# A change to a kernel

A Trainium2 kernel in raw Bass. Each change is traced through the code before it is run; then its result is given, and at the end why.

## The inputs

From the reference program:

~~~python
D_MODEL = 1024
BATCH = 1
SEQ = 512
DEPTH = 1
DEC_BATCH = 8
DEC_SEQ = 8
PAST_LEN = 1024
PAGE_SIZE = 128
N_ATT_HEADS = 16
ATT_HEAD_DIM = 64
N_KV_HEADS = 4
GQA = N_ATT_HEADS // N_KV_HEADS
ATT_WIDTH = N_ATT_HEADS * ATT_HEAD_DIM
KV_WIDTH = 2 * N_KV_HEADS * ATT_HEAD_DIM
BLK = 64
N_SEL = 16
WINDOW = 512
N_BRANCH = 3
Q_BLOCK = 128
N_BUCKETS = 32
MAX_DISTANCE = 128
SSD_HEADS = 16
SSD_HEAD_DIM = 64
SSD_INNER = SSD_HEADS * SSD_HEAD_DIM
SSD_GROUPS = 2
SSD_STATE = 128
CONV_W = 4
CONV_DIM = SSD_INNER + 2 * SSD_GROUPS * SSD_STATE
CHUNK = 128
D_MIX = ATT_WIDTH + SSD_INNER
D_FF = 2816
IN_SPLITS = (ATT_WIDTH, KV_WIDTH, KV_WIDTH, KV_WIDTH, N_BRANCH * N_ATT_HEADS, SSD_INNER, CONV_DIM, SSD_HEADS)
D_IN = ATT_WIDTH + 3 * KV_WIDTH + N_BRANCH * N_ATT_HEADS + SSD_INNER + CONV_DIM + SSD_HEADS
EPS = 1e-6
kernel_name = 'hymba_nsa_ssd_macaron_step'
~~~

The reference program's inputs, by name, type and shape:

~~~text
x_prompt: float32 [1, 512, 1024]
x_sample: float32 [8, 8, 1024]
cache_cmp_kv: float32 [1, 80, 128, 4, 2, 64]
cache_slc_kv: float32 [1, 80, 128, 4, 2, 64]
cache_win_kv: float32 [1, 8, 512, 4, 2, 64]
state_ssm: float32 [1, 8, 16, 64, 128]
state_conv: float32 [1, 8, 3, 1536]
page_table: int32 [8, 8]
rel_table: float32 [32, 16]
ffn1_pre: float32 [1, 1024]
ffn1_post: float32 [1, 1024]
ffn1_w_in: float32 [1, 1024, 5632]
ffn1_w_out: float32 [1, 2816, 1024]
mix_pre: float32 [1, 1024]
mix_post: float32 [1, 1024]
w_in: float32 [1, 1024, 5184]
w_out: float32 [1, 2048, 1024]
att_out_norm: float32 [1, 1024]
cmp_pe: float32 [1, 64, 2, 64]
w_cmp: float32 [1, 64, 2, 64, 64]
conv_w: float32 [1, 4, 1536]
conv_b: float32 [1, 1536]
dt_bias: float32 [1, 16]
a_log: float32 [1, 16]
d_skip: float32 [1, 16]
ssd_norm: float32 [1, 1024]
ffn2_pre: float32 [1, 1024]
ffn2_post: float32 [1, 1024]
ffn2_w_in: float32 [1, 1024, 5632]
ffn2_w_out: float32 [1, 2816, 1024]
~~~

## The kernel

This version passes the check below. Parts that the changes do not touch are left out, as marked.

~~~python
from contextlib import ExitStack
import numpy as np
import concourse.bass as bass
from concourse import mybir
F32 = mybir.dt.float32
I32 = mybir.dt.int32
F32R = mybir.dt.float32r
ALU = mybir.AluOpType
ACT = mybir.ActivationFunctionType
AXX = mybir.AxisListType.X
D_MODEL, SEQ, DEC_BATCH, DEC_SEQ, PAST_LEN, PAGE = 1024, 512, 8, 8, 1024, 128
N_HEADS, HD, N_KV, GQA = 16, 64, 4, 4
# ... lines 13 to 15 left out
SSD_INNER, CONV_DIM, D_MIX, D_FF, N_BRANCH = 1024, 1536, 2048, 2816, 3
# ... lines 17 to 20 left out
P = 128
NS = DEC_BATCH * DEC_SEQ
T = SEQ + NS
TILES = [(i * P, P) for i in range(SEQ // P)] + [(SEQ, NS)]
KD = D_MODEL // P
KF = D_FF // P
KC_XBC = CONV_DIM // P
PAGES = PAST_LEN // PAGE
# ... lines 29 to 66 left out
    block = (2 * (order % PAGES) + order // PAGES).astype(np.float32)
# ... lines 68 to 82 left out
class Chain:
    def __init__(self, eng, sem):
        self.eng, self.sem, self.n, self.base, self.per = eng, sem, 0, None, 0
    def link(self, ins):
        self.n += 1
        ins.then_inc(self.sem, 1)
        self.eng.wait_ge(self.sem, self.n if self.base is None else self.base + self.n)
# ... lines 90 to 97 left out
def build(nc, io, out):
    with ExitStack() as ctx:
# ... lines 100 to 119 left out
        rstd, sacc, sqr = norm_rows[:, 0, :], norm_rows[:, 1, :], norm_rows[:, 2:4, :]
# ... lines 121 to 130 left out
        def part(name, o, *dims, dt=F32):
            v = nc.alloc_sbuf_tensor_at(name, [P] + list(dims), dt, offset=arena_at + 4 * o)
            return v[tuple([slice(None)] * (len(dims) + 1))]
        PS = ctx.enter_context(nc.psum_tensor("PS", [P, 8, 512], F32))
        def at(o, *dims):
            n = int(np.prod(dims))
            assert o + n <= AW, (o, n)
            v = arena[:, o:o + n]
            if len(dims) == 1:
                return v
            names = "abcd"[:len(dims)]
            return v.rearrange("p (" + " ".join(names) + ") -> p " + " ".join(names),
                               **{c: d for c, d in zip(names[1:], dims[1:])})
# ... lines 144 to 154 left out
        class Pages:
            def __init__(self):
# ... lines 157 to 160 left out
                self.s_t, self.s_k, self.s_added, self.s_vc, self.s_ck, self.s_cross = (sem("cp_" + n) for n in ("t", "k", "added", "vc", "ck", "cross"))
# ... lines 162 to 192 left out
            def keep_values(self, dve, bank):
                dve.wait_ge(self.s_t, 1)
                dve.tensor_copy(vc_all[:, :, :].rearrange("n a (h e) -> n h a e", h=N_KV),
                                PS[0:ALL_PAGES, bank, :].rearrange("n (h a e) -> n h a e", h=N_KV, a=2)).then_inc(self.s_vc, 1)
        def setup(nrm, pages, x, ex):
# ... lines 198 to 235 left out
            ld_t, ld_s, ld_g, ld_x, s_mm, s_cv, s_bias, s_xt, s_g, s_scr, s_tab, s_fr = (
# ... lines 237 to 240 left out
            with nc.Block() as block:
# ... lines 242 to 260 left out
                def _(act):
# ... lines 262 to 285 left out
                    for c in range(2):
                        act.wait_ge(s_w[c], 64)
                        for q in range(4):
                            act.copy(weights(1 - c, c, q), weights(c, c, q)).then_inc(s_wc, 1)
                    act.wait_ge(s_xt, 10)
                    act.wait_ge(s_scr, 48)
                    for k in range(KD):
                        nrm.square(act, k)
# ... lines 294 to 297 left out
                    act.wait_ge(s_ch, 1)
                    act.mul(small[:, 2, :], small[:, 2, :], -1.0).then_inc(s_ch, 1)
                    act.wait_ge(s_ch, 2)
                    nrm.take_root(act)
# ... lines 302 to 308 stand in the diff
                        nrm.add(pool, k)
                @block.tensor
                def _(pe):
                    pe.wait_ge(s_cv, 3)
# ... lines 313 to 318 left out
                    m.then_inc(s_mm, 1)
# ... lines 320 to 327 left out
                    m.then_inc(s_mm, 1)
# ... lines 329 to 331 left out
                    for i, (t0, n) in enumerate(TILES):
                        for q in range(2):
# ... lines 334 to 340 left out
                            m.then_inc(s_mm, 1)
# ... lines 342 to 345 left out
                    pe.transpose(PS[:, 7, 64:124], gnat[0:60, 1, :], ident[0:60, 0:60]).then_inc(s_mm, 1)
# ... lines 347 to 366 left out
                def _(dve):
# ... lines 368 to 372 left out
                    dve.tensor_tensor(tab2[0:33, 1, :], tabl[0:33, :], tab2.bitcast(F32)[0:33, 0, :], ALU.subtract).then_inc(s_cv, 1)
# ... lines 374 to 376 left out
                    dve.wait_ge(s_mm, 1)
# ... lines 378 to 382 left out
                    dve.wait_ge(s_mm, 2)
# ... lines 384 to 393 left out
                    for i, (t0, n) in enumerate(TILES):
                        for q in range(2):
                            dve.wait_ge(s_mm, 3 + u)
# ... lines 397 to 399 left out
                    dve.wait_ge(s_mm, 13)
# ... lines 401 to 419 left out
                            if c == 0:
                                dve.wait_ge(ld_p[u % 4], 32 * EIGHT)
                            pages_set_out(u, c)
                    dve.wait_ge(s_out_of, 16)
# ... lines 424 to 430 stand in the diff
                n = int(np.prod(dims))
                if o is None:
                    assert n <= 3 * T
                    high = nc.alloc_sbuf_tensor_at(name + "_h", [P] + list(dims), F32R, offset=rows_at + 4 * T)
                    self.h = high[tuple([slice(None)] * (len(dims) + 1))]
                else:
                    self.h = part(name + "_h", o, *dims, dt=F32R)
                self.l = part(name + "_l", o + n if low is None else low, *dims, dt=F32R)
                self.h_f32 = self.h.bitcast(F32)
        HALF = T // 2
        def both(bank):
            return PS[:, bank:bank + 2, 0:HALF]
        def cut(row):
            return row.rearrange("p (a n) -> p a n", a=2)
        def product(pe, bank, w, wk, x, xk, start, stop):
            passes = [(w.h, x.h), (w.h, x.l), (w.l, x.h)]
            for j, (a, b) in enumerate(passes):
                for half in range(2):
                    m = pe.matmul(PS[:, bank + half, 0:HALF], a[:, wk, :], b[:, xk, half * HALF:(half + 1) * HALF],
                                  start=start and j == 0, stop=stop and j == 2)
            return m
        class Norm:
            def __init__(self, tag, src, own=None):
# ... lines 454 to 456 left out
                self.sq, self.acc, self.tot, self.root = (sem(tag + n) for n in ("_sq", "_acc", "_tot", "_root"))
# ... lines 458 to 487 left out
            def take_root(self, act, bank=6, parts=1):
                act.wait_ge(self.tot, parts)
                if self.floored:
                    act.activation(cut(rstd[:, :]), both(bank), ACT.Ln).then_inc(self.root, 1)
                else:
                    act.activation(cut(rstd[:, :]), both(bank), ACT.Ln, bias=eps_sb[:, 0:1]).then_inc(self.root, 1)
                act.wait_ge(self.root, 1)
                act.activation(rstd[:, :], rstd[:, :], ACT.Exp, scale=-0.5).then_inc(self.root, 1)
        class Tail:
# ... lines 497 to 499 left out
            def scale(self, dve, k):
                if k == 0:
                    dve.wait_ge(self.post.root, 2)
                dve.scalar_tensor_tensor(self.y[:, k, :], self.y[:, k, :], gT[:, 8 * self.gain + k:8 * self.gain + k + 1],
                                         rstd[:, :], ALU.mult, ALU.mult).then_inc(self.s_w, 1)
# ... lines 505 to 514 left out
        A_H = 16128
        A_W = A_H + KF * T
        A_EV = A_W + 7168
        A_RAW = A_EV + 3456
        A_Y = A_W + 6528
        A_XG = A_H + 5696
        A_FIRST = 13824
        A_T2 = 4 * 2304
        assert A_Y == 35328 and A_RAW + 4096 <= AW
        class Operands:
            B11, B21, T3, T1, T2, T4, B22 = range(7)
            def __init__(self, tag):
                self.all = part(f"{tag}_x", 0, 7, 2, KD // 2, HALF, dt=F32R)
                self.all_f32 = self.all.bitcast(F32)
                self.sums = [part(f"{tag}_xs{j}", 2304 * j + 1152, KD // 2, HALF) for j in range(7)]
                self.xg = at(A_XG, KD, T)
            def block(self, j):
                return self.all[:, j, 0, :, :], self.all[:, j, 1, :, :]
            def rows_h(self, k):
                return self.all[:, k // 4:k // 4 + 6:5, 0, k % 4, :]
            def rows_h_f32(self, k):
                return self.all_f32[:, k // 4:k // 4 + 6:5, 0, k % 4, :]
            def rows_l(self, k):
                return self.all[:, k // 4:k // 4 + 6:5, 1, k % 4, :]
            def of(self, k, half):
                return self.all[:, k // 4 + 5 * half, 0, k % 4, :], self.all[:, k // 4 + 5 * half, 1, k % 4, :]
            def quarter(self, low, half):
# ... lines 542 to 548 stand in the diff
                self.wv = w_in.rearrange("(k p) n -> p k n", p=P)
            def load(self, sp, c):
                for side in range(2):
                    sp.dma_start(self.raw[c % 2][side], self.wv[:, :, c * P + side * D_FF:(c + 1) * P + side * D_FF]).then_inc(self.land[c % 2][side], 16)
            def landed(self, eng, c, side):
# ... lines 554 to 567 stand in the diff
            wS = Split(f"{tag}_ws", A_W + 5120, 2, 4, P)
            sums_R = part(f"{tag}_sr", A_W + 2048 + 1024, 2, 4, P)
            sums_S = part(f"{tag}_ss", A_W + 5120 + 1024, 2, 4, P)
            kept = [part(f"{tag}_kept{j}", A_EV + 864 * j, 3, HALF) for j in range(2)]
            part_e = [part(f"{tag}_e{j}", A_EV + 1728 + HALF * j, HALF) for j in range(2)]
            gate = [part(f"{tag}_gate{j}", A_EV + 2304 + T * j, T) for j in range(2)]
            h = part(f"{tag}_h", A_H, KF, T)
            hh, hl = part(f"{tag}_h_h", 0, KF, T, dt=F32R), part(f"{tag}_h_l", A_H, KF, T, dt=F32R)
            hh_f32 = hh.bitcast(F32)
            kp = KF // 2
            out_raw = [part(f"{tag}_out_raw0", A_RAW + 2048, kp, P), part(f"{tag}_out_raw1", A_RAW + 640, kp, P)]
            ow = [Split(f"{tag}_out_w0", None, kp, P, low=A_W), Split(f"{tag}_out_w1", A_W + 2048, kp, P, low=A_W + 5120)]
# ... lines 580 to 587 left out
            last = ahead is None
            ynat = at(9216, 5, D_MODEL)
            s_turn, s_kept, s_floor = sem(tag + "_turn"), sem(tag + "_kept"), sem(tag + "_floor")
            s_xh, s_xl, s_xg, s_sum, s_th, s_tl = (sem(f"{tag}_{n}") for n in ("xh", "xl", "xg", "xsum", "th", "tl"))
            s_hA, s_lA, s_hR, s_lR, s_hB, s_lB, s_hS, s_lS, s_r = (sem(f"{tag}_{n}") for n in ("wha", "wla", "whr", "wlr", "whb", "wlb", "whs", "wls", "wsum"))
            s_mm, s_c1, s_c7, s_c2, s_ga, s_gb, s_e, s_ha, s_hb, s_gr, s_silu, s_prod, s_hh, s_hl = (
# ... lines 594 to 601 stand in the diff
            def load_out(sp, s, m):
                sp.dma_start(out_raw[s], ov[:, s * kp:(s + 1) * kp, bass.ds(m * P, P)]).then_inc(out_land[s], 16)
            with nc.Block() as block:
                @block.sync
                def _(sp):
                    ex.load(sp, 1)
# ... lines 608 to 629 stand in the diff
                        early(sp)
                    with sp.Fori(1, KD) as m:
                        for s in range(2):
# ... lines 633 to 646 left out
                        sp.wait_ge(s_out, 16 * outs[0])
                @block.gpsimd
                def _(pool):
# ... lines 650 to 682 stand in the diff
                        xh, xl = x.block(j)
                        for k in range(KD // 2):
                            for n, (a, b) in enumerate([(wh, xh), (wh, xl), (wl, xh)]):
                                m = pe.matmul(PS[:, bank, 0:HALF], a[:, k, :], b[:, k, :], start=(start and k == 0 and n == 0),
# ... lines 687 to 729 stand in the diff
                    for k, side in ([(k, side) for k in range(KD) for side in range(2)] if tail is not None else
                                    [(k, side) for side in range(2) for k in range(KD)]):
                        if tail is not None and side == 0:
# ... lines 733 to 748 stand in the diff
                            for s in range(2):
                                pe.wait_ge(o_l[s], m + 1)
                                if s == 0 and not (known(m) and m < 2):
                                    pe.wait_ge(o_ev, m - 1)
                                for k in range(kp):
# ... lines 754 to 756 left out
                                    for n, (a, b) in enumerate([(ow[s].h, hh), (ow[s].h, hl), (ow[s].l, hh)]):
                                        for half in range(2):
                                            end = pe.matmul(PS[:, 2 * c + half, 0:HALF], a[:, k, :], b[:, q, half * HALF:(half + 1) * HALF],
                                                            start=(q == 0 and n == 0), stop=(q == KF - 1 and n == 2))
                                end.then_inc(o_mm[s], 1)
                    if last:
                        post_norm.total(pe)
                        for k in range(KD):
                            pe.wait_ge(left.s_res, k + 1)
                            if k == 3:
                                pe.wait_ge(post_norm.root, 2)
# ... lines 768 to 773 left out
                @block.scalar
                def _(act):
                    def scaled(k):
                        act.activation(x.xg[:, k, :], xT[:, k, :], ACT.Copy, scale=gain(k)).then_inc(s_xg, 1)
                    def round_x(n, j):
                        act.wait_ge(s_sum, n)
# ... lines 780 to 798 stand in the diff
                        act.copy(kept[c % 2][:, 0, :], PS[:, 4 * (c % 2), 0:HALF]).then_inc(s_c1, 1)
                    def keep_seventh(c):
                        act.wait_ge(s_mm, done(c, P7))
                        act.copy(kept[c % 2][:, 1, :], PS[:, 4 * (c % 2) + 2, 0:HALF]).then_inc(s_c7, 1)
                    def keep_second(c):
                        act.wait_ge(s_mm, done(c, P6))
                        act.copy(kept[c % 2][:, 2, :], PS[:, 4 * (c % 2), 0:HALF]).then_inc(s_c2, 1)
                    def silu(c):
                        act.wait_ge(s_gr, c + 1)
                        act.activation(gate[c % 2], gate[c % 2], ACT.Silu).then_inc(s_silu, 1)
                    def round_out(s, m):
                        act.wait_ge(out_land[s], (m + 1) * 16)
                        if known(m) and m == 0:
                            if s == 1:
                                act.wait_ge(s_mm, done(LAST, P5))
                        else:
                            act.wait_ge(o_mm[s], m)
                        act.copy(ow[s].h, out_raw[s]).then_inc(o_h[s], 1)
                    def round_h(n):
                        a, b, freed = SPREAD[n]
                        act.wait_ge(s_mm, done(LAST, freed))
# ... lines 820 to 853 stand in the diff
                            round_out(0, 0)
                        keep_seventh(c)
                        if c == LAST:
                            round_h(0)
                        keep_second(c)
                        if c < LAST:
                            round_R(c + 1)
                            round_B(c + 1)
# ... lines 862 to 865 left out
                    silu(LAST)
# ... lines 867 to 876 left out
                    if last:
                        post_norm.take_root(act)
                        for k in range(KD):
# ... lines 880 to 882 left out
                            act.copy(ynat[0:NS, 4, c0:c0 + P], PS[0:NS, b + 1, 0:P]).then_inc(s_kept, 1)
# ... lines 884 to 888 left out
                def _(dve):
                    def rest_of_rows(k):
                        dve.wait_ge(s_xh, k + 1)
                        dve.scalar_tensor_tensor(x.rows_l(k), cut(xT[:, k, :]), gain(k), x.rows_h_f32(k), ALU.mult, ALU.subtract).then_inc(s_xl, 1)
                    def first_x_sums():
                        dve.wait_ge(s_xg, KD)
                        dve.tensor_tensor(x.sums[x.T3], x.quarter(0, 1), x.quarter(1, 1), ALU.subtract).then_inc(s_sum, 1)
                        dve.tensor_tensor(x.sums[x.T1], x.quarter(0, 0), x.quarter(0, 1), ALU.subtract).then_inc(s_sum, 1)
                    def third_x_sum():
                        dve.wait_ge(s_sum, 2)
                        if tail is None:
                            dve.wait_ge(s_mm, 1)
# ... lines 901 to 907 stand in the diff
                        if j == x.T3:
                            dve.wait_ge(s_sum, 3)
                        if j == x.T2:
# ... lines 911 to 939 stand in the diff
                        dve.tensor_tensor(h[:, c, 0:HALF], kept[c % 2][:, 2, :], PS[:, 4 * (c % 2) + 2, 0:HALF], ALU.subtract).then_inc(s_ha, 1)
                    def gate_second_half(c):
# ... lines 942 to 954 stand in the diff
                        if known(m) and m == 0:
                            dve.wait_ge(s_mm, done(LAST, P3 if s else P2))
                        dve.tensor_tensor(ow[s].l, out_raw[s], ow[s].h_f32, ALU.subtract).then_inc(o_l[s], 1)
                    def rest_of_h(n):
                        a, b, freed = SPREAD[n]
# ... lines 960 to 1005 stand in the diff
                        rest_of_B(c)
                        rest_of_S(c)
                        hidden(c - 1)
                        gate_first_half(c)
                        if c < LAST:
                            rest_of_A(c + 1)
                        else:
                            rest_of_out(0, 0)
                        difference(c)
                        if c == LAST:
                            rest_of_h(0)
                        up_second_half(c)
                        if c < LAST:
                            rest_of_R(c + 1)
                    rest_of_h(1)
                    up_first_half(LAST)
                    gate_second_half(LAST)
                    gate_scaled(LAST)
# ... lines 1024 to 1029 left out
                    for m in range(KD):
# ... lines 1031 to 1033 left out
                        if m == 0:
                            dve.tensor_tensor(floor, rstd[:, :], rstd[:, :], ALU.mult).then_inc(s_floor, 1)
# ... lines 1036 to 1038 left out
                        dve.tensor_copy(cut(y[:, m, :]), both(2 * (m % 2))).then_inc(o_ev, 1)
# ... lines 1040 to 1059 left out
        O_END = O_XP + KC_XBC * XP
        O_WCMP = O_Z + 5 * ATT_WIDTH + 5 * 48 + 256 + 5 * 2 * SEQ
# ... lines 1062 to 1091 left out
        def mixer_in(narrow, nrm, tail):
# ... lines 1093 to 1099 left out
            raw = [part(f"mq_raw{s}", -(-O_END // 8) * 8 + s * KD * P, KD, P) for s in range(2)]
# ... lines 1101 to 1122 left out
            s_cv, s_u, s_last, s_lt, s_row = (sem("cv_" + n) for n in ("taps", "silu", "last", "t", "row"))
            NX, NZ = KC_XBC // 2, SSD_INNER // P // 2
            s_dch, s_ach, s_sp = sem("dt_dch"), sem("dt_ach"), sem("dt_l")
            with nc.Block() as block:
                @block.sync
                def _(sp):
# ... lines 1129 to 1153 left out
                    for first, count, col in ((GQA, NX, COL_Z + SSD_INNER), (GQA + NX, NZ, COL_Z)):
                        with sp.Fori(0, count) as i:
                            for s in range(2):
                                sp.wait_ge(s_l[s], i + first)
                                sp.dma_start(raw[s], w_in[:, :, bass.ds(col + (2 * i + s) * P, P)]).then_inc(q_land[s], 16)
# ... lines 1159 to 1174 left out
                def _(pe):
# ... lines 1176 to 1192 left out
                    pe.wait_ge(nrm.root, 2)
# ... lines 1194 to 1255 left out
                def _(act):
                    def round_piece(p):
# ... lines 1258 to 1263 left out
                        act.copy(kvw[p % 2].h, kvr[p % 2] if p else narrow.first).then_inc(s_wh, 1)
                    def round_chunk(s, n, land_sem, value):
# ... lines 1266 to 1268 left out
                        act.copy(q_ws[s].h, raw[s]).then_inc(s_h[s], 1)
# ... lines 1270 to 1272 left out
                    for k in range(KD):
                        act.wait_ge(tail.s_res, k + 1)
# ... lines 1275 to 1279 left out
                    act.copy(rtok[:, 0:4], PS[:, 5, 0:4]).then_inc(s_rtc, 1)
                    act.copy(rtok[0:NS, 4:5], PS[0:NS, 5, 4:5]).then_inc(s_rtc, 1)
# ... lines 1282 to 1287 left out
                    def keep_samples(p, u):
                        act.wait_ge(mm, u + 1)
                        act.activation(nat[0:NS, p // 2, 4, 0:WP], PS[0:NS, u % 4, 0:WP], ACT.Copy, scale=rtok[0:NS, 4:5])
                        act.copy(nat[0:NS, p // 2, 4, WP:2 * WP], PS[64:64 + NS, u % 4, 0:WP]).then_inc(ev, 1)
# ... lines 1292 to 1308 left out
                    def silu(k):
                        act.wait_ge(s_cv, 8 * (k // 2) + 7 + k % 2)
                        act.wait_ge(s_last, 2 * (k // 2) + 2)
                        c = cv[k % 2]
                        act.activation(uT[:, k, 0:SEQ], c[:, 0:SEQ], ACT.Silu)
                        act.activation(uT[:, k, SEQ:T].rearrange("p (b t) -> p b t", t=DEC_SEQ),
                                       c[:, XP_S:XP].rearrange("p (b r) -> p b r", r=XP_RUN)[:, :, 0:DEC_SEQ],
                                       ACT.Silu).then_inc(s_u, 1)
# ... lines 1317 to 1335 left out
                def _(dve):
                    def rest_of_x(k):
                        dve.wait_ge(s_xh, k + 1)
                        dve.scalar_tensor_tensor(xh.l[:, k, :], xT[:, k, :], gain(k), xh.h_f32[:, k, :], ALU.mult, ALU.subtract).then_inc(s_xl, 1)
                    def rest_of_piece(p):
                        dve.wait_ge(s_wh, p + 1)
                        dve.tensor_tensor(kvw[p % 2].l, kvr[p % 2] if p else narrow.first, kvw[p % 2].h_f32, ALU.subtract).then_inc(s_wl, 1)
# ... lines 1343 to 1352 left out
                    dve.wait_ge(tail.s_res, KD)
# ... lines 1354 to 1356 left out
                    dve.wait_ge(nrm.root, 2)
                    dve.tensor_tensor(gates[0:64, 0:EARLY], PS[0:64, 6, 0:EARLY], rstd[0:64, 0:EARLY], ALU.mult).then_inc(s_ev2, 1)
                    dve.tensor_tensor(gates[64:P, EARLY:T], PS[64:P, 7, 0:T - EARLY], rstd[64:P, EARLY:T], ALU.mult).then_inc(s_ev2, 1)
# ... lines 1360 to 1904 left out
        SLOTS = 3
# ... lines 1906 to 1920 left out
        def attend_prompt():
# ... lines 1922 to 1935 left out
            raw = at(O_WCMP + 2 * HD * HD - 1024, 2, P)
# ... lines 1937 to 1959 left out
            BS, BT, BO, BK = 0, 3, 5, 7
# ... lines 1961 to 1977 left out
            with nc.Block() as block:
# ... lines 1979 to 2270 left out
                def _(dve):
# ... lines 2272 to 2294 left out
                    def finish(G):
                        kv, br, i = groups[G]
                        gates = sg[:, i, 12 * kv:12 * kv + 12].rearrange("p (g r) -> p r g", r=3)[:, 1 + br, :]
                        sums = PS[:, BO + G % 2, 0:GQA * (HD + 1)].rearrange("p (g n) -> p g n", g=GQA)
# ... lines 2299 to 2355 left out
                    def shares():
# ... lines 2357 to 2361 left out
                        gate = mx[:, 1, :].rearrange("p (i h) -> p i h", i=4)
# ... lines 2363 to 2387 left out
                    dve.tensor_copy(raw[:, 0, :], PS[:, BT, 0:P]).then_inc(C["raw"], 1)
# ... lines 2389 to 2436 left out
        def attend_sample():
# ... lines 2438 to 2484 left out
            with nc.Block() as block:
                @block.sync
                def _(sp):
# ... lines 2488 to 2494 left out
                    pages = pages_of(sp, 2, 0, PAGES)
# ... lines 2496 to 2498 left out
                    for b in range(DEC_BATCH):
                        if b + SLOTS < DEC_BATCH:
                            pages = pages_of(sp, b + SLOTS, 0, PAGES)
# ... lines 2502 to 2784 left out
        def mixer_out(ahead):
# ... lines 2786 to 2788 left out
            raw, land, wv, order = mo_first.raw, mo_first.land, mo_first.wv, mo_first.order
# ... lines 2790 to 2797 left out
            nrm = Norm("mo_post", y)
            tail = Tail("mo", y, GMPOST, nrm)
# ... lines 2800 to 2931 left out
        pages = Pages()
        rows = Operands("f1")
        setup(f1_norm, pages, rows, f1_weights)
        tail = ffn("f1", f1_weights, io["ffn1_w_out"].rearrange("a k n -> (a k) n"), G1PRE, G1POST, f1_norm, rows, pages=pages, beside=copies,
# ... lines 2936 to 2944 left out
        tail = mixer_out(f2_weights.load_first)
# ... lines 2946 to 2955 left out
def kernel(**inputs):
# ... lines 2957 to 2966 left out
    for name, a in arrays.items():
        io[name[3:]] = nc.dram_tensor(name, a.shape, _mybir.dt.from_np(a.dtype), kind="ExternalInput").ap()
# ... lines 2969 to 2972 left out
~~~

## The check

Each version is built for the chip and then run in the instruction-level simulator with its race detector on. The run must end, and the outputs must be finite and agree with the reference within bounds. A version can fail by a data race, a semaphore race, a deadlock, NaN or inf, wrong values, a read of memory that it has not written, or a refusal by the build. The simulator fills memory that was never written with NaN and refuses most reads of bytes that still belong to an earlier tile. The race detector takes semaphore waits and drains, with what follows from them, as order. Queue order serves between TensorE's matmuls and transposes, except in the row-tile case below; on another engine it does not order a compute instruction's write after an earlier compute instruction's read, whatever the distance. It also counts as data races, when nothing orders them, two engines on one PSUM bank and 32-partition quadrant, reads included; two matmuls from different row tiles of one tiling mode into one bank and quadrant; and two Pool instructions in which different Q7 cores both read or both write the same 16 partitions, the cores being counted from each operand's start partition. A wait on an engine's compute instruction covers its earlier compute instructions. Most reads of SBUF or PSUM bytes last written under another tensor's name are refused, padding included.

## Change 1, to the kernel above

~~~diff
--- before.py
+++ after.py
@@ -302,7 +302,7 @@
                     act.wait_ge(s_out_of, 16)
                     for k in range(KD):
                         act.activation(x.rows_h(k), cut(xT[:, k, :]), ACT.Copy, scale=gain(k)).then_inc(s_xh, 1)
-                    ex.round_first(act, 0)
+                    ex.round_whole(act, 0, 0)
                 @block.gpsimd
                 def _(pool):
                     for k in range(1, KD):
@@ -424,7 +424,7 @@
                     for k in range(KD):
                         dve.wait_ge(s_xh, k + 1)
                         dve.scalar_tensor_tensor(x.rows_l(k), cut(xT[:, k, :]), gain(k), x.rows_h_f32(k), ALU.mult, ALU.subtract).then_inc(s_xl, 1)
-                    ex.rest_of_first(dve, 0)
+                    ex.rest_of_whole(dve, 0, 0)
                     pages.cross(dve, 0, LOTS)
         class Split:
             def __init__(self, name, o, *dims, low=None):
@@ -542,7 +542,8 @@
                 return self.xg[:, 4 * low:4 * low + 4, HALF * half:HALF * half + HALF]
         class Expansion:
             def __init__(self, tag, w_in, first_at):
-                self.w0 = [Split(f"{tag}_w0g", first_at, KD, P), Split(f"{tag}_w0u", A_EV, KD, P)]
+                self.whole = [[Split(f"{tag}_w0g", first_at, KD, P), Split(f"{tag}_w0u", A_EV, KD, P)],
+                              [Split(f"{tag}_w1g", A_H + 2 * T, KD, P), Split(f"{tag}_w1u", A_H + 2 * T + 2048, KD, P)]]
                 self.s_w0h, self.s_w0l = ([sem(f"{tag}_w0{n}{side}") for side in range(2)] for n in ("h", "l"))
                 self.raw = [[part(f"{tag}_raw{c}{side}", A_RAW + 2048 * (1 - c) + 1024 * side, KD, P) for side in range(2)] for c in range(2)]
                 self.land = [[sem(f"{tag}_land{c}{side}") for side in range(2)] for c in range(2)]
@@ -554,14 +555,14 @@
                 eng.wait_ge(self.land[c % 2][side], 16 * (c // 2 + 1))
             def load_first(self, sp):
                 self.load(sp, 0)
-            def round_first(self, act, side):
-                self.landed(act, 0, side)
-                act.copy(self.w0[side].h, self.raw[0][side]).then_inc(self.s_w0h[side], 1)
-            def rest_of_first(self, dve, side):
-                dve.wait_ge(self.s_w0h[side], 1)
-                dve.tensor_tensor(self.w0[side].l, self.raw[0][side], self.w0[side].h_f32, ALU.subtract).then_inc(self.s_w0l[side], 1)
+            def round_whole(self, act, c, side):
+                self.landed(act, c, side)
+                act.copy(self.whole[c][side].h, self.raw[c][side]).then_inc(self.s_w0h[side], 1)
+            def rest_of_whole(self, dve, c, side):
+                dve.wait_ge(self.s_w0h[side], c + 1)
+                dve.tensor_tensor(self.whole[c][side].l, self.raw[c][side], self.whole[c][side].h_f32, ALU.subtract).then_inc(self.s_w0l[side], 1)
         def ffn(tag, ex, w_out, pre, post, nrm, x, tail=None, pages=None, beside=None, ahead=None, early=None):
-            raw, w0, s_w0l = ex.raw, ex.w0, ex.s_w0l
+            raw, whole, s_w0l = ex.raw, ex.whole, ex.s_w0l
             wA = Split(f"{tag}_wa", A_W, KD, P)
             wR = Split(f"{tag}_wr", A_W + 2048, 2, 4, P)
             wB = Split(f"{tag}_wb", A_W + 4096, 4, P)
@@ -594,8 +595,11 @@
                 sem(f"{tag}_{n}") for n in ("mm", "c1", "c7", "c2", "ga", "gb", "e", "ha", "hb", "gr", "silu", "prod", "hh", "hl"))
             gain = lambda k: gT[:, 8 * pre + k:8 * pre + k + 1]
             P1, P2, P7, P5, P6, Q4, P3 = range(1, 8)
+            WHOLE = 2
             def done(c, n=P3):
-                return 2 + 7 * (c - 1) + n if c else 2
+                return 2 * WHOLE + 7 * (c - WHOLE) + n if c >= WHOLE else 2 * c + 2
+            def nth(c):
+                return c - WHOLE + 1
             LAST = KF - 1
             SPREAD = [(0, 4, P1), (4, 8, P2), (8, 12, P7), (12, 16, P5), (16, 20, P6), (20, 21, Q4), (21, 22, Q4)]
             chunk_of = {k: n for n, (a, b, _) in enumerate(SPREAD) for k in range(a, b)}
@@ -608,22 +612,22 @@
                     if pages is not None:
                         pages.spread_keys(sp)
                     for c in range(2, KF):
-                        if c == 2:
+                        if c < 2 + WHOLE:
                             for side in range(2):
-                                sp.wait_ge(s_w0l[side], 1)
+                                sp.wait_ge(s_w0l[side], c - 1)
                         else:
-                            sp.wait_ge(s_lA, c - 2)
-                            sp.wait_ge(s_lB, c - 2)
-                            sp.wait_ge(s_r, 4 * (c - 2))
+                            sp.wait_ge(s_lA, nth(c - 2))
+                            sp.wait_ge(s_lB, nth(c - 2))
+                            sp.wait_ge(s_r, 4 * nth(c - 2))
                         ex.load(sp, c)
                         if beside is not None and c < 2 + 2 * KD:
                             beside(sp, (c - 2) // 2, c % 2)
                     if pages is not None:
                         sp.wait_ge(pages.s_k, 64)
                     for s in range(2):
-                        sp.wait_ge(s_lA, LAST - 1 + s)
-                        sp.wait_ge(s_lB, LAST - 1 + s)
-                        sp.wait_ge(s_r, 4 * (LAST - 1 + s))
+                        sp.wait_ge(s_lA, nth(LAST - 1 + s))
+                        sp.wait_ge(s_lB, nth(LAST - 1 + s))
+                        sp.wait_ge(s_r, 4 * nth(LAST - 1 + s))
                         load_out(sp, s, 0)
                     if early is not None:
                         sp.wait_ge(s_mm, done(LAST))
@@ -650,33 +654,31 @@
                     def first_sums(c):
                         ex.landed(pool, c, 0)
                         ex.landed(pool, c, 1)
-                        if c > 1:
+                        if c > WHOLE:
                             pool.wait_ge(s_mm, done(c - 1, P7))
                         pool.tensor_tensor(sums_R[:, 1, :, :], raw[c % 2][0][:, 0:4, :], raw[c % 2][1][:, 0:4, :], ALU.add).then_inc(s_r, 1)
-                        if c > 1:
+                        if c > WHOLE:
                             pool.wait_ge(s_mm, done(c - 1, P5))
                         pool.tensor_tensor(sums_R[:, 0, :, :], raw[c % 2][1][:, 0:4, :], raw[c % 2][1][:, 4:8, :], ALU.add).then_inc(s_r, 1)
                     def second_sums(c):
-                        pool.wait_ge(s_r, 4 * c - 2)
-                        if c > 1:
+                        pool.wait_ge(s_r, 4 * nth(c) - 2)
+                        if c > WHOLE:
                             pool.wait_ge(s_mm, done(c - 1, P6))
                         pool.tensor_tensor(sums_S[:, 0, :, :], sums_R[:, 0, :, :], raw[c % 2][0][:, 0:4, :], ALU.add).then_inc(s_r, 1)
-                        pool.wait_ge(s_r, 4 * c - 1)
-                        if c > 1:
+                        pool.wait_ge(s_r, 4 * nth(c) - 1)
+                        if c > WHOLE:
                             pool.wait_ge(s_mm, done(c - 1, P3))
                         pool.tensor_tensor(sums_S[:, 1, :, :], sums_S[:, 0, :, :], raw[c % 2][0][:, 4:8, :], ALU.add).then_inc(s_r, 1)
-                    first_sums(1)
-                    second_sums(1)
-                    for c in range(2, KF):
+                    for c in range(WHOLE, KF):
                         first_sums(c)
                         second_sums(c)
                 @block.tensor
                 def _(pe):
-                    def both_sides(k, side):
-                        w = w0[side]
+                    def both_sides(c, k, side):
+                        w = whole[c][side]
                         for n, (a, e) in enumerate([(w.h, 0), (w.h, 1), (w.l, 0)]):
                             for half in range(2):
-                                m = pe.matmul(PS[:, 2 * side + half, 0:HALF], a[:, k, :], x.of(k, half)[e],
+                                m = pe.matmul(PS[:, 4 * c + 2 * side + half, 0:HALF], a[:, k, :], x.of(k, half)[e],
                                               start=(k == 0 and n == 0), stop=(k == KD - 1 and n == 2))
                         return m
                     def quarter(bank, wh, wl, j, start):
@@ -687,43 +689,41 @@
                                               stop=(k == KD // 2 - 1 and n == 2), skip_group_check=True)
                         m.then_inc(s_mm, 1)
                     def pair(c):
-                        b = 4 * (c % 2)
-                        pe.wait_ge(s_lA, c)
-                        if c > 2:
-                            pe.wait_ge(s_hb, c - 2)
-                        elif c == 2:
-                            pe.wait_ge(s_gr, 1)
+                        b, n = 4 * (c % 2), nth(c)
+                        fresh = c < 2 + WHOLE
+                        pe.wait_ge(s_lA, n)
+                        if fresh:
+                            pe.wait_ge(s_gr, c - 1)
+                        else:
+                            pe.wait_ge(s_hb, n - 2)
                         quarter(b, wA.h[:, 0:4, :], wA.l[:, 0:4, :], x.B11, True)
-                        if c > 2:
-                            pe.wait_ge(s_ga, c - 2)
+                        if not fresh:
+                            pe.wait_ge(s_ga, n - 2)
                         quarter(b + 1, wA.h[:, 4:8, :], wA.l[:, 4:8, :], x.B21, True)
-                        pe.wait_ge(s_lR, c)
-                        if c == 1:
-                            pe.wait_ge(nrm.root, 1)
+                        pe.wait_ge(s_lR, n)
+                        if fresh:
+                            pe.wait_ge(s_prod, c - 1)
+                        else:
+                            pe.wait_ge(s_ha, n - 2)
+                        if n == 1:
                             pe.wait_ge(s_tl, 1)
-                        elif c == 2:
-                            pe.wait_ge(s_prod, 1)
-                        else:
-                            pe.wait_ge(s_ha, c - 2)
                         quarter(b + 2, wR.h[:, 1, :, :], wR.l[:, 1, :, :], x.T3, True)
-                        if c == 1:
+                        if n == 1:
                             pe.wait_ge(s_tl, 2)
-                            if pages is not None:
-                                pe.wait_ge(pages.s_vc, 1)
-                        elif c > 2:
-                            pe.wait_ge(s_gb, c - 2)
+                        if not fresh:
+                            pe.wait_ge(s_gb, n - 2)
                         quarter(b + 3, wR.h[:, 0, :, :], wR.l[:, 0, :, :], x.T1, True)
-                        pe.wait_ge(s_lS, c)
-                        pe.wait_ge(s_c1, c)
-                        if c == 1:
+                        pe.wait_ge(s_lS, n)
+                        pe.wait_ge(s_c1, n)
+                        if n == 1:
                             pe.wait_ge(s_tl, 3)
                         quarter(b, wS.h[:, 0, :, :], wS.l[:, 0, :, :], x.T2, False)
-                        pe.wait_ge(s_lB, c)
-                        pe.wait_ge(s_c7, c)
-                        if c == 1:
+                        pe.wait_ge(s_lB, n)
+                        pe.wait_ge(s_c7, n)
+                        if n == 1:
                             pe.wait_ge(s_tl, 4)
                         quarter(b + 2, wB.h[:, :, :], wB.l[:, :, :], x.T4, False)
-                        pe.wait_ge(s_e, c)
+                        pe.wait_ge(s_e, n)
                         quarter(b + 3, wS.h[:, 1, :, :], wS.l[:, 1, :, :], x.B22, False)
                     if tail is not None:
                         tail.post.total(pe)
@@ -733,16 +733,25 @@
                             pe.wait_ge(s_xl, k + 1)
                         if k == 0:
                             pe.wait_ge(s_w0l[side], 1)
-                        m = both_sides(k, side)
+                        m = both_sides(0, k, side)
                         if k == KD - 1:
                             m.then_inc(s_mm, 1)
                         if tail is not None and side == 1:
                             nrm.total_part(pe, k, 6)
                     if pages is not None:
                         pages.turn_values(pe, 7)
-                    for c in range(1, KF):
+                    for side in range(2):
+                        pe.wait_ge(s_w0l[side], 2)
+                        if side == 1:
+                            pe.wait_ge(nrm.root, 1)
+                            if pages is not None:
+                                pe.wait_ge(pages.s_vc, 1)
+                        for k in range(KD):
+                            m = both_sides(1, k, side)
+                        m.then_inc(s_mm, 1)
+                    for c in range(WHOLE, KF):
                         pair(c)
-                    pe.wait_ge(s_gb, LAST - 1)
+                    pe.wait_ge(s_gb, nth(LAST) - 1)
                     for i in turns(pe, True, KD // 2):
                         for c in range(2):
                             m = 2 * i + c
@@ -780,19 +789,19 @@
                         act.copy(x.block(j)[0], x.sums[j]).then_inc(s_th, 1)
                     def round_A(c):
                         ex.landed(act, c, 0)
-                        if c > 1:
+                        if c > WHOLE:
                             act.wait_ge(s_mm, done(c - 1, P2))
                         act.copy(wA.h, raw[c % 2][0]).then_inc(s_hA, 1)
                     def round_B(c):
                         ex.landed(act, c, 1)
-                        if c > 1:
+                        if c > WHOLE:
                             act.wait_ge(s_mm, done(c - 1, Q4))
                         act.copy(wB.h, raw[c % 2][1][:, 4:8, :]).then_inc(s_hB, 1)
                     def round_R(c):
-                        act.wait_ge(s_r, 4 * c - 2)
+                        act.wait_ge(s_r, 4 * nth(c) - 2)
                         act.copy(wR.h, sums_R).then_inc(s_hR, 1)
                     def round_S(c):
-                        act.wait_ge(s_r, 4 * c)
+                        act.wait_ge(s_r, 4 * nth(c))
                         act.copy(wS.h, sums_S).then_inc(s_hS, 1)
                     def keep_first(c):
                         act.wait_ge(s_mm, done(c, P1))
@@ -820,34 +829,37 @@
                         act.wait_ge(s_prod, b)
                         act.copy(hh[:, a:b, :], h[:, a:b, :]).then_inc(s_hh, 1)
                     if tail is not None:
-                        ex.round_first(act, 0)
+                        ex.round_whole(act, 0, 0)
                         tail.post.prime(act, 1)
                         tail.post.take_root(act)
-                    ex.round_first(act, 1)
+                    ex.round_whole(act, 0, 1)
                     for k in range(KD):
                         if tail is not None:
                             act.wait_ge(tail.s_res, k + 1)
                             act.activation(x.rows_h(k), cut(xT[:, k, :]), ACT.Copy, scale=gain(k)).then_inc(s_xh, 1)
                             nrm.square_alone(act, k)
                         scaled(k)
+                        if k in (3, 6):
+                            ex.round_whole(act, 1, k // 6)
                     if tail is not None:
                         nrm.prime(act, 2)
-                    round_A(1)
-                    round_R(1)
-                    if tail is not None:
                         nrm.take_root(act, 6, KD)
+                    round_A(WHOLE)
                     round_x(1, x.T3)
                     round_x(2, x.T1)
-                    round_B(1)
+                    round_R(WHOLE)
+                    silu(0)
                     round_x(3, x.T2)
-                    round_S(1)
-                    for c in range(1, KF):
-                        if c > 1:
+                    round_B(WHOLE)
+                    round_S(WHOLE)
+                    silu(1)
+                    for c in range(WHOLE, KF):
+                        if c > WHOLE:
                             round_S(c)
-                        silu(c - 1)
+                            silu(c - 1)
+                        else:
+                            round_x(4, x.T4)
                         keep_first(c)
-                        if c == 1:
-                            round_x(4, x.T4)
                         if c < LAST:
                             round_A(c + 1)
                         else:
@@ -901,7 +913,7 @@
                         dve.tensor_tensor(x.sums[x.T2], x.sums[x.T3], x.quarter(0, 0), ALU.subtract).then_inc(s_sum, 1)
                     def last_x_sum():
                         dve.wait_ge(s_sum, 3)
-                        dve.wait_ge(s_mm, done(0))
+                        dve.wait_ge(s_mm, done(1))
                         dve.tensor_tensor(x.sums[x.T4], x.sums[x.T2], x.quarter(1, 0), ALU.add).then_inc(s_sum, 1)
                     def rest_of_x(n, j):
                         dve.wait_ge(s_th, n)
@@ -911,29 +923,29 @@
                             dve.wait_ge(s_sum, 4)
                         dve.tensor_tensor(x.block(j)[1], x.sums[j], x.block(j)[0].bitcast(F32), ALU.subtract).then_inc(s_tl, 1)
                     def rest_of_A(c):
-                        dve.wait_ge(s_hA, c)
+                        dve.wait_ge(s_hA, nth(c))
                         dve.tensor_tensor(wA.l, raw[c % 2][0], wA.h_f32, ALU.subtract).then_inc(s_lA, 1)
                     def rest_of_B(c):
-                        dve.wait_ge(s_hB, c)
+                        dve.wait_ge(s_hB, nth(c))
                         dve.tensor_tensor(wB.l, raw[c % 2][1][:, 4:8, :], wB.h_f32, ALU.subtract).then_inc(s_lB, 1)
                     def rest_of_R(c):
-                        dve.wait_ge(s_hR, c)
-                        dve.wait_ge(s_r, 4 * c - 1)
+                        dve.wait_ge(s_hR, nth(c))
+                        dve.wait_ge(s_r, 4 * nth(c) - 1)
                         dve.tensor_tensor(wR.l, sums_R, wR.h_f32, ALU.subtract).then_inc(s_lR, 1)
                     def rest_of_S(c):
-                        dve.wait_ge(s_hS, c)
+                        dve.wait_ge(s_hS, nth(c))
                         dve.tensor_tensor(wS.l, sums_S, wS.h_f32, ALU.subtract).then_inc(s_lS, 1)
                     def gate_first_half(c):
-                        dve.wait_ge(s_c1, c)
+                        dve.wait_ge(s_c1, nth(c))
                         dve.wait_ge(s_mm, done(c, P2))
                         dve.tensor_tensor(gate[c % 2][:, 0:HALF], kept[c % 2][:, 0, :], PS[:, 4 * (c % 2) + 1, 0:HALF], ALU.add).then_inc(s_ga, 1)
                     def difference(c):
-                        dve.wait_ge(s_c7, c)
+                        dve.wait_ge(s_c7, nth(c))
                         dve.wait_ge(s_mm, done(c, P5))
                         dve.tensor_tensor(part_e[c % 2], PS[:, 4 * (c % 2) + 3, 0:HALF], kept[c % 2][:, 1, :], ALU.subtract).then_inc(s_e, 1)
                     def up_second_half(c):
-                        dve.wait_ge(s_e, c)
-                        dve.wait_ge(s_c2, c)
+                        dve.wait_ge(s_e, nth(c))
+                        dve.wait_ge(s_c2, nth(c))
                         dve.tensor_tensor(h[:, c, HALF:T], part_e[c % 2], PS[:, 4 * (c % 2), 0:HALF], ALU.add).then_inc(s_hb, 1)
                     def up_first_half(c):
                         dve.wait_ge(s_mm, done(c, Q4))
@@ -942,13 +954,13 @@
                         dve.wait_ge(s_mm, done(c, P3))
                         dve.tensor_tensor(gate[c % 2][:, HALF:T], kept[c % 2][:, 2, :], PS[:, 4 * (c % 2) + 3, 0:HALF], ALU.add).then_inc(s_gb, 1)
                     def gate_scaled(c):
-                        dve.wait_ge(s_ga, c)
-                        dve.wait_ge(s_gb, c)
+                        dve.wait_ge(s_ga, nth(c))
+                        dve.wait_ge(s_gb, nth(c))
                         dve.tensor_tensor(gate[c % 2], gate[c % 2], rstd[:, :], ALU.mult).then_inc(s_gr, 1)
                     def hidden(c):
                         dve.wait_ge(s_silu, c + 1)
-                        dve.wait_ge(s_ha, c)
-                        dve.wait_ge(s_hb, c)
+                        dve.wait_ge(s_ha, nth(c))
+                        dve.wait_ge(s_hb, nth(c))
                         dve.tensor_tensor(h[:, c, :], h[:, c, :], gate[c % 2], ALU.mult).then_inc(s_prod, 1)
                     def rest_of_out(s, m):
                         dve.wait_ge(o_h[s], m + 1)
@@ -960,46 +972,56 @@
                         dve.wait_ge(s_hh, n + 1)
                         dve.tensor_tensor(hl[:, a:b, :], h[:, a:b, :], hh_f32[:, a:b, :], ALU.subtract).then_inc(s_hl, 1)
                     if tail is None:
-                        ex.rest_of_first(dve, 1)
+                        ex.rest_of_whole(dve, 0, 1)
                     else:
-                        ex.rest_of_first(dve, 0)
+                        ex.rest_of_whole(dve, 0, 0)
                         tail.scale(dve, 0)
                         for k in range(KD):
                             tail.add(dve, k)
                             if k == 0:
-                                ex.rest_of_first(dve, 1)
+                                ex.rest_of_whole(dve, 0, 1)
                                 rest_of_rows(0)
                             if k + 1 < KD:
                                 tail.scale(dve, k + 1)
                             if k:
                                 rest_of_rows(k)
+                            if k == 4:
+                                ex.rest_of_whole(dve, 1, 0)
                     if pages is not None:
                         pages.add(dve)
-                    rest_of_A(1)
+                        ex.rest_of_whole(dve, 1, 0)
+                    ex.rest_of_whole(dve, 1, 1)
+                    def gate_whole(c):
+                        dve.wait_ge(nrm.root, 2)
+                        dve.wait_ge(s_mm, 2 * c + 1)
+                        dve.tensor_tensor(cut(gate[c]), both(4 * c), cut(rstd[:, :]), ALU.mult).then_inc(s_gr, 1)
+                    def hidden_whole(c):
+                        dve.wait_ge(s_silu, c + 1)
+                        dve.wait_ge(s_mm, 2 * c + 2)
+                        dve.scalar_tensor_tensor(cut(h[:, c, :]), cut(gate[c]), -1.0, both(4 * c + 2), ALU.mult, ALU.mult).then_inc(s_prod, 1)
                     first_x_sums()
-                    rest_of_R(1)
+                    if pages is not None:
+                        pages.keep_values(dve, 7)
                     third_x_sum()
                     rest_of_x(1, x.T3)
-                    if pages is not None:
-                        pages.keep_values(dve, 7)
+                    gate_whole(0)
+                    rest_of_A(WHOLE)
                     rest_of_x(2, x.T1)
+                    rest_of_R(WHOLE)
+                    hidden_whole(0)
+                    rest_of_x(3, x.T2)
+                    gate_whole(1)
+                    rest_of_B(WHOLE)
+                    rest_of_S(WHOLE)
                     last_x_sum()
-                    rest_of_B(1)
-                    rest_of_S(1)
-                    dve.wait_ge(nrm.root, 2)
-                    for side in range(2):
-                        dve.wait_ge(s_mm, side + 1)
-                    dve.tensor_tensor(cut(gate[0]), both(0), cut(rstd[:, :]), ALU.mult).then_inc(s_gr, 1)
-                    rest_of_x(3, x.T2)
-                    dve.wait_ge(s_silu, 1)
-                    dve.scalar_tensor_tensor(cut(h[:, 0, :]), cut(gate[0]), -1.0, both(2), ALU.mult, ALU.mult).then_inc(s_prod, 1)
-                    gate_first_half(1)
+                    hidden_whole(1)
                     rest_of_x(4, x.T4)
-                    rest_of_A(2)
-                    difference(1)
-                    up_second_half(1)
-                    rest_of_R(2)
-                    for c in range(2, KF):
+                    gate_first_half(WHOLE)
+                    rest_of_A(WHOLE + 1)
+                    difference(WHOLE)
+                    up_second_half(WHOLE)
+                    rest_of_R(WHOLE + 1)
+                    for c in range(WHOLE + 1, KF):
                         up_first_half(c - 1)
                         gate_second_half(c - 1)
                         gate_scaled(c - 1)
~~~

### Trace

**Step 1. Hunks in order.**
- Setup: `round_first` and `rest_of_first` become `round_whole(act, 0, 0)` and `rest_of_whole(dve, 0, 0)`.
- `Expansion`: `whole[0]` keeps its places. `whole[1]` is new at `A_H + 2 * T` and 2048 further on. `s_w0h` and `s_w0l` now count to 2.
- `done`, `nth`, `WHOLE = 2`: the `s_mm` numbering and the per-chunk numbering shift.
- SP: the waits before loads 2, 3 and later, and before `load_out`.
- Pool: sums start at chunk 2, and `s_r` goes by `nth`.
- PE: `both_sides(c, ...)` uses banks 4c to 4c+3. The chunk 1 loop is new, and `pair` starts at 2.
- ACT: `round_whole(act, 1, ...)` at k = 3 and 6. The rounds of x, `silu(0)` and `silu(1)` are reordered.
- DVE: `nth` in the waits; `last_x_sum` waits `done(1)`; `gate_whole` and `hidden_whole` are new; the prologue is reordered.

**Step 2. Space and names of `whole[1]`.** T = 576, so A_H = 16128, A_W = 28800, A_EV = 35968, A_RAW = 39424, A_XG = 21824. `whole[1][0]` takes words 17280 to 19328 and `whole[1][1]` takes 19328 to 21376. Both lie below xg at 21824 and above h[:, 1], which ends at 17280. Each h is written by ACT and each l by DVE before PE reads them. h[:, 2] is first written by DVE in `up_second_half(2)`, after `s_mm` counts of chunk 2, which follow chunk 1's matmuls on PE. Whether the pages' buffers or `mixer_out`'s y lie in 17280 to 21376 stands in left-out lines.

**Step 3. The `s_mm` count.** Chunk 0 gives 1 and 2, chunk 1 gives 3 and 4. `done(0)` = 2, `done(1)` = 4, `done(2, P1)` = 4 + 0 + 1 = 5, and `done(21)` = 4 + 133 + 7 = 144, which is 4 + 20 × 7. The numbering agrees.

**Step 4. Loads.** c = 2 waits `s_w0l` ≥ 1, which frees raw[0]. c = 3 waits ≥ 2, which frees raw[1]. c = 4 waits `s_lA` ≥ 1, `s_lB` ≥ 1 and `s_r` ≥ 4, all from chunk 2. The last pair waits for nth(20) = 19 and nth(21) = 20, which are the final counts.

**Step 5. Banks.** Chunk 1 side 0 writes banks 4 and 5; side 1 writes 6 and 7 after `nrm.root` ≥ 1 and, with pages, `s_vc` ≥ 1. That covers the Ln's read and `keep_values`. `pair(2)` writes bank 0 after `s_gr` ≥ 1 and bank 2 after `s_prod` ≥ 1. `pair(3)` takes banks 4 and 6 after counts 2. Each is ordered by the reader's increment, and the second bank of each pair is covered by the same read.

**Step 6. Does ACT's prologue progress?** Take f1. After the k loop: `round_A(2)` (chunk 2 landed), `round_x(1, x.T3)` on `s_sum` ≥ 1, `round_x(2, x.T1)` on ≥ 2, `round_R(2)` on `s_r` ≥ 2, `silu(0)` on `s_gr` ≥ 1, `round_x(3, x.T2)` on `s_sum` ≥ 3, `round_B(2)`, `round_S(2)` on `s_r` ≥ 4, `silu(1)` on `s_gr` ≥ 2. Pool meets `s_r` with no wait on DVE beyond the loads. The remainder depends on DVE's order.

**Step 7. DVE's prologue, f1, by hand.**
- `rest_of_whole(dve, 0, 1)`, `pages.add`, `rest_of_whole(1, 0)` and `(1, 1)`: `s_w0h` reaches 2 in ACT's loop.
- `first_x_sums()`: `s_xg` ≥ 8, then `s_sum` goes to 2.
- `keep_values`: PE turns the values after chunk 0.
- `third_x_sum()`: `s_sum` ≥ 2 and `s_mm` ≥ 1, then `s_sum` = 3.
- `rest_of_x(1, x.T3)`: `s_th` ≥ 1 and `s_sum` ≥ 3, both met.
- `gate_whole(0)`: root 2 and `s_mm` ≥ 1, so `s_gr` = 1.
- `rest_of_A(2)`, `rest_of_x(2, x.T1)`, `rest_of_R(2)`, `hidden_whole(0)`: `s_hA`, `s_th` = 2, `s_hR`, `s_r` ≥ 3, `s_silu` = 1 and `s_mm` = 2 all come.
- `rest_of_x(3, x.T2)`: what does it wait for?

**Step 8. The waits inside `rest_of_x` for T2.** The function begins with `dve.wait_ge(s_th, n)`. ACT's third rounding gives 3 after `silu(0)`, so that is met. Next come `if j == x.T3: dve.wait_ge(s_sum, 3)` and `if j == x.T2:` followed by the line at the head of the next hunk, `dve.wait_ge(s_sum, 4)`. The line numbers join: 910 is the `if`, 911 is that wait. The wait protects `x.sums[x.T2]`, which `last_x_sum` reads and whose bytes the difference then overwrites as `x.block(j)[1]`.

**Step 9. Who brings `s_sum` to 4?** The increments shown are two in `first_x_sums`, one in `third_x_sum` and one in `last_x_sum`, all on DVE. The old prologue called `last_x_sum()` before `rest_of_x(3, x.T2)`. The new one reads `rest_of_x(3, x.T2)`, `gate_whole(1)`, `rest_of_B(WHOLE)`, `rest_of_S(WHOLE)`, `last_x_sum()`. At `rest_of_x(3, ...)` the count is 3. The fourth increment lies later in the same stream, behind this wait. VectorE is a strict FIFO, by the Trainium skill's PSUM page ("Engine vs sequencer instructions"), so nothing passes it. Could another engine supply the count? ACT's `round_x` only waits on `s_sum`, and neither PE nor Pool increments it in the printed lines. The semaphore is made per tag, so nothing carries over from another call either.

**Step 10. What then stands still.** DVE never reaches `gate_whole(1)`, so `s_gr` stays 1 and ACT stops at `silu(1)`. PE finishes chunk 1, and in `pair(2)` it passes B11, B21, T3 and T1 but lacks `s_lS` ≥ 1, since `rest_of_S` is behind the stuck wait. SP stops at load 4, which needs `s_lB` ≥ 1. The block cannot end. This holds on every schedule, since it depends on one engine's own order.

**Step 11. Remaining places.** `last_x_sum` on `done(1)` is right for block 5, read by chunk 1's rows. In f1 the w0g bytes appear, from the `tail is None` wait on `s_mm` ≥ 1, to lie in T2's block, and the third sum still has that wait. `gate[0]` begins at 38272, past w0u's end at 38016. `kept[0]` is written after `s_mm` 5, so w0u has been read. `hidden_whole` takes one PSUM input and SBUF otherwise, as the old form did. The tail case has the same prologue and the same stuck wait.

**Step 12. Weighing.** An overlap of `whole[1]` with unseen live data is possible but not shown. The self-wait in `rest_of_x(3, x.T2)` is certain and falls in the first `ffn`. The forecast is a hang with DVE waiting for `s_sum` ≥ 4 while it stands at 3.

Verdict before the run: it deadlocks (chance of passing: 3 in 100).

### Result

The version deadlocked.

~~~text
DeadlockException: Deadlock detected!
simulate(): machine quiescent with 10 timeline(s) still parked — deadlock:
  Core 0: DVE waits for an instruction of its own.
  The program has branches, so an instruction said to be still to come may never run.
  Core 0: DVE is stuck at I-5121 (TensorTensor, kernel.py:924): f1_xsum (Sem194) is 3 and must be >= 4. DVE I-5131 (TensorTensor, kernel.py:917) would add 1, but comes 6 instructions after this wait, on the same engine.
  Core 0: ACT is stuck at I-4632 (Activation, kernel.py:817): f1_gr (Sem215) is 1 and must be >= 2. DVE I-5124 (TensorTensor, kernel.py:997) would add 1, but comes 2 instructions after I-5121, where DVE is stuck; 20 more instructions would add to it.
  Core 0: SP is stuck at I-1558 (EventSemaphore, just before kernel.py:553): f1_wlb (Sem202) is 0 and must be >= 1. DVE I-5126 (TensorTensor, kernel.py:930) would add 1, but comes 3 instructions after I-5121, where DVE is stuck; 19 more instructions would add to it.
  Core 0: PE is stuck at I-2194 (EventSemaphore, just before kernel.py:688): f1_wls (Sem204) is 0 and must be >= 1. DVE I-5128 (TensorTensor, kernel.py:937) would add 1, but comes 4 instructions after I-5121, where
~~~

## Trying a fix

Step 9 found this: DVE's I-5121 at line 924 is `rest_of_x(3, x.T2)`, with `f1_xsum` at 3, and I-5131 is `last_x_sum()`. The T2 rest must follow that sum; moving it down leaves `gate_whole(1)` and the B and S rests ahead of the `done(1)` wait.

~~~diff
--- before.py
+++ after.py
@@ -1010,9 +1010,9 @@
                     rest_of_R(WHOLE)
                     hidden_whole(0)
-                    rest_of_x(3, x.T2)
                     gate_whole(1)
                     rest_of_B(WHOLE)
                     rest_of_S(WHOLE)
                     last_x_sum()
+                    rest_of_x(3, x.T2)
                     hidden_whole(1)
                     rest_of_x(4, x.T4)
~~~

`last_x_sum()` needs `s_sum` 3 and `s_mm` 4, and neither depends on the moved call, so `s_sum` reaches 4 first. `s_tl` keeps its order, and `gate_whole(1)` still follows `hidden_whole(0)`, which orders the reuse of `gate[0]`. The remaining risk is a hidden fault: words 17280 to 21376 of `whole[1]` may hold live data of the pages or of the tail's y, whose places are not printed. Chance of passing: 70 in 100.

The patched version passed the check.

The pass confirms that the reordering removes the self-wait and that no second fault shows in this check; the patched version was not run on a chip. The patch cures the fault and keeps the rest of the change. It gives up the early place of the T2 rest, which in this version must follow `last_x_sum()` and so its `done(1)` wait. Calling `last_x_sum()` just before the unmoved `rest_of_x(3, x.T2)` would also do by the printed waits, but was not run. The try's remark on `gate[0]` holds by way of ACT: `gate_whole(1)` itself writes `gate[1]`, but `silu(1)` waits for its count, which covers `hidden_whole(0)`, and `hidden_whole(1)` waits for `silu(1)` before `gate_first_half(WHOLE)` writes `gate[0]`.

## Why change 1 failed

The rule is that an engine cannot get past a wait that can be met only with an increment it issues later itself. It comes from the message, and the strict FIFO of VectorE that step 9 cites agrees. The wait also stands in the earlier passing kernel, where `last_x_sum()` came first in DVE's order. A chip would hang too: the wait precedes its only increment in one queue.

The trace in hindsight. Steps 8 and 9 decided it. Steps 6, 7 and 10 match the parked engines. One false remark: step 4, "which are the final counts"; 20 is final for `s_lA` and `s_lB`, but 19 is one short of it. Step 2's doubt about unseen data at words 17280 to 21376 rested on left-out lines. The patched version leaves `whole[1]` where it was and passed, so no overlap there fails this check. Step 11's place for w0g was a hedged guess, since `first_at` is not printed.

To carry over. When calls on one engine are reordered, recount each semaphore that the same engine both increments and waits on, and check that no wait needs an increment that comes later in that stream.
